# A change to a kernel

A Trainium2 kernel in Tile for eight cores. Each change is traced through the code before it is run; then its result is given, and at the end why.

## The inputs

From the reference program:

~~~python
D_MODEL = 1024
BATCH = 1
SEQ = 1024
DEPTH = 1
HEAD_DIM = 64
SWA_Q_HEADS = 8
SWA_KV_HEADS = 2
SWA_GROUP = SWA_Q_HEADS // SWA_KV_HEADS
WINDOW = 128
SWA_BLOCK = 128
DIFF_HEADS = 4
DIFF_QBLOCK = 128
ROPE_THETA = 10000.0
N_EXPERTS = 32
TOP_K = 4
D_FF = D_MODEL
SWIGLU_LIMIT = 7.0
SWIGLU_ALPHA = 1.702
MOE_BLOCK = 128
RMS_EPS = 1e-5
SWA_Q_W = SWA_Q_HEADS * HEAD_DIM
SWA_KV_W = SWA_KV_HEADS * HEAD_DIM
DIFF_QK_W = DIFF_HEADS * 2 * HEAD_DIM
DIFF_V_W = DIFF_HEADS * 2 * HEAD_DIM
IN_SPLITS = (SWA_Q_W, SWA_KV_W, SWA_KV_W, DIFF_QK_W, DIFF_QK_W, DIFF_V_W, D_MODEL, D_MODEL)
IN_WIDTH = sum(IN_SPLITS)
kernel_name = "hybrid_swa_sink_diffattn_gated_moe"
_drawn_inputs = setup_float32
def setup_float32(seed: int = 0) -> dict:
    key = jax.random.key(0)
    ks = jax.random.split(key, 22)
    n = lambda k, shape, s: jax.random.normal(k, shape, jnp.float32) * s
    L, D, E, F = DEPTH, D_MODEL, N_EXPERTS, D_FF
    return {
        "x": n(ks[0], (BATCH, SEQ, D), 1.0),
        "attn_norm_g": 1.0 + n(ks[1], (L, D), 0.01),
        "w_in": n(ks[2], (L, D, IN_WIDTH), D ** -0.5),
        "b_in": n(ks[3], (L, IN_WIDTH), 0.02),
        "swa_sinks": n(ks[4], (L, SWA_Q_HEADS), 0.5),
        "diff_lambda_q1": n(ks[5], (L, HEAD_DIM), 0.1),
        "diff_lambda_k1": n(ks[6], (L, HEAD_DIM), 0.1),
        "diff_lambda_q2": n(ks[7], (L, HEAD_DIM), 0.1),
        "diff_lambda_k2": n(ks[8], (L, HEAD_DIM), 0.1),
        "diff_subln_g": 1.0 + n(ks[9], (L, 2 * HEAD_DIM), 0.01),
        "w_swa_out": n(ks[10], (L, SWA_Q_W, D), SWA_Q_W ** -0.5),
        "w_diff_out": n(ks[11], (L, DIFF_V_W, D), DIFF_V_W ** -0.5),
        "w_o": n(ks[12], (L, D, D), D ** -0.5),
        "ffn_norm_g": 1.0 + n(ks[13], (L, D), 0.01),
        "router_w": n(ks[14], (L, D, E), D ** -0.5),
        "router_b": n(ks[15], (L, E), 0.01),
        "w1": n(ks[16], (L, E, D, 2 * F), D ** -0.5),
        "b1": n(ks[17], (L, E, 2 * F), 0.01),
        "w2": n(ks[18], (L, E, F, D), F ** -0.5),
        "b2": n(ks[19], (L, E, D), 0.01),
        "final_norm_g": 1.0 + n(ks[20], (D,), 0.01),
    }
def setup_float32(seed=0):
    import zlib
    import numpy as np
    out = dict(_drawn_inputs(seed))
    spreads = {}
    factors = {'swa_sinks': 7.391,
     'diff_lambda_q1': 29.08,
     'diff_subln_g': 7.894,
     'b1': 8.0,
     'b2': 46.537,
     'final_norm_g': 200.0,
     'ffn_norm_g': 2.922,
     'router_b': 8.872}
    for name, (base, spread) in spreads.items():
        noise = np.random.default_rng([zlib.crc32(name.encode()), seed]).standard_normal(out[name].shape)
        drawn = base * np.exp(spread * noise) if base else spread * noise
        out[name] = __import__('jax').numpy.asarray(drawn.astype(out[name].dtype))
    for name, factor in factors.items():
        out[name] = (out[name] * factor).astype(out[name].dtype)
    return out
def setup_inputs():
    return {k: jnp.asarray(v).astype(jnp.bfloat16) for k, v in setup_float32(0).items()}
~~~

## The kernel

This version passes the check below. Parts that the changes do not touch are left out, as marked.

~~~python
import math
import ml_dtypes
import numpy as np
import concourse.bass as bass
from concourse import mybir
F32 = mybir.dt.float32
BF16 = mybir.dt.bfloat16
FP16 = mybir.dt.float16
U32 = mybir.dt.uint32
I32 = mybir.dt.int32
ACT = mybir.ActivationFunctionType
ALU = mybir.AluOpType
AX = mybir.AxisListType
SEQ = 1024
D = 1024
NT = 8
EPS = 1e-5
NE = 8
NEG = -1.0e30
GROUPS = [list(range(8))]
def input_shard_spec():
    ax = ("core_a", "core_b", "hbm")
    return {
        "x": (None, ax, None),
        "w1": (None, ax[:2], None, None),
        "b1": (None, ax[:2], None),
        "w2": (None, ax[:2], ax[2], None),
    }
def _tables():
    pos = np.arange(SEQ, dtype=np.float32)
    inv = 10000.0 ** (-np.arange(0, 64, 2, dtype=np.float32) / 64)
    ang = pos[:, None] * inv[None, :].astype(np.float32)
    c, s = np.cos(ang).T, np.sin(ang).T
    c64 = np.concatenate([c, c], 0)
    s64 = np.concatenate([-s, s], 0)
    tab = np.stack([np.concatenate([c64, c64], 0), np.concatenate([s64, s64], 0)], 1)
    return tab.astype(np.float16)
def _consts():
    i = np.arange(128)
    ident = np.eye(128)
    perm = np.zeros((128, 128))
    for m in range(128):
        g, r = divmod(m, 64)
        perm[g * 64 + (r + 32) % 64, m] = 1.0
    tri = (i[:, None] < i[None, :]).astype(np.float64)
    ones = np.ones((128, 128))
    iota = np.broadcast_to(np.arange(128)[None, :], (128, 128))
    return np.concatenate([ident, perm, tri, ones, iota], 1).astype(np.float16)
def _masks():
    i = np.arange(128)
    mprev = np.where(i[None, :] > i[:, None], 0.0, NEG)
    mcur = np.where(i[None, :] <= i[:, None], 0.0, NEG)
    return np.concatenate([mprev, mcur, mcur.T, mprev.T, np.full((128, 128), NEG)], 1).astype(ml_dtypes.bfloat16)
def _f_consts():
    p = np.arange(128)[:, None]
    thr = np.broadcast_to(np.array([128.0 * j for j in range(NT)] + [1e9])[None, :], (128, NT + 1))
    tokid = np.arange(NT)[None, :] * 128 + p
    return np.concatenate([thr, tokid, p, SEQ + p, -(SEQ + p)], 1).astype(np.float32)
def kernel(tc, ins, outs):
    nc = tc.nc
# ... lines 61 to 69 left out
    hdram = nc.dram_tensor("h_all", [SEQ, D], FP16)
    ydram = nc.dram_tensor("y_part", [SEQ + 128, D], BF16)
    from contextlib import ExitStack
    with ExitStack() as stk:
# ... lines 74 to 78 left out
        def psA():
            return psp[0].tile([128, 1024], F32, name="psA", tag="A", bufs=nbuf["A"])
        def psB():
            return psp[0].tile([128, 1024], FP16, name="psB", tag="B", bufs=nbuf["B"])
        def psB32():
            return psp[0].tile([128, 512], F32, name="psB", tag="B", bufs=nbuf["B"])
        def psC(shape):
            return psp[0].tile(shape, F32, name="psC", tag="C", bufs=nbuf["C"])
        def dep(i, on):
            if on is not None:
                tc.add_manual_dep(i.ins, on.ins.name, mybir.DependencyInfo(mybir.DependencyClass.Sync, mybir.DependencyReason.DATA), reason="prefetch order")
            return i
        fstk = stk.enter_context(ExitStack())
        mp = fstk.enter_context(tc.sbuf_pool(name="mix", bufs=1, side="right"))
# ... lines 93 to 95 left out
        xl = mp.tile([128, D], BF16, name="xl")
        nc.sync.dma_start(out=xl[:], in_=x_d)
        cst = cp.tile([128, 5 * 128], FP16, name="cst")
# ... lines 99 to 102 left out
        ones = cst[:, 384:512]
        iota = cst[:, 512:640]
        gat = ap.tile([128, D], BF16, name="gat")
        nc.scalar.dma_start(out=gat[:], in_=ins["attn_norm_g"][0].partition_broadcast(128))
        def wcols(off, n):
            return w_in[:, bass.ds(off, n)].rearrange("(k p) c -> p k c", p=128)
        wq = ap.tile([128, 8, 128], BF16, name="wq")
        wkk = ap.tile([128, 8, 128], BF16, name="wkk")
        wvg = ap.tile([128, 8, 448], BF16, name="wvg")
# ... lines 112 to 115 left out
        mhalf = cp.tile([128, 8], F32, name="mhalf")
        nc.vector.memset(mhalf[:], -0.5)
        x2 = cp.tile([128, D], F32, name="x2")
        gall = cp.tile([128, NT, 32], F32, name="gall")
        pows = []
        def rstd_of(pool, ssq, n, width, name):
            v = pool.tile([128, width], F32, name=name + "v")
            nc.vector.tensor_scalar(v[:], ssq, 1.0 / n, EPS, op0=ALU.mult, op1=ALU.add)
            r = pool.tile([128, width], F32, name=name + "r")
            pows.append(nc.gpsimd.tensor_tensor(r[:], v[:], mhalf[:, 0:width], op=ALU.pow))
            return r
        sqn = wk.tile([128, D], BF16, name="sqn", tag="sqn", bufs=1)
        ssn = wk.tile([128, 1], F32, name="ssn", tag="ssn", bufs=1)
# ... lines 129 to 131 left out
        bqk = ap.tile([128, 2], BF16, name="bqk")
        bcol = b_in.rearrange("a b -> b a")
        with nc.allow_non_contiguous_dma(reason="tiny bias columns"):
            dep(nc.gpsimd.dma_start(out=bqk[0:64, 0:1], in_=bcol[bass.ds(768 + pid * 64, 64), :]), after_r1)
            dep(nc.gpsimd.dma_start(out=bqk[64:128, 0:1], in_=bcol[bass.ds(pid * 64, 64), :]), after_r1)
            dep(nc.gpsimd.dma_start(out=bqk[0:64, 1:2], in_=bcol[bass.ds(1280 + pid * 64, 64), :]), after_r1)
            dep(nc.gpsimd.dma_start(out=bqk[64:128, 1:2], in_=bcol[bass.ds(512 + (pid // 4) * 64, 64), :]), after_r1)
        bvg = ap.tile([1, 448], BF16, name="bvg")
# ... lines 140 to 143 left out
        hm = ap.tile([128, 8, 128], FP16, name="hm")
        hA = ap.tile([128, NT, 8, 128], FP16, name="hA")
        tp = psB()
        for h in range(2):
            hs = slice(h * 512, (h + 1) * 512)
            xn = wk.tile([128, 512], FP16, name="xn", tag="xn")
# ... lines 150 to 152 left out
            nc.scalar.copy(hm[:].rearrange("p k c -> p (k c)")[:, hs], tp[:, hs])
        with tc.collective(replica_groups=GROUPS, shared_outs=[hA[:]], sems=2) as cc:
            incs = []
            for h in range(2):
# ... lines 157 to 160 left out
        mark = ap.tile([128, 1], FP16, name="mark")
        after_ag = nc.vector.tensor_copy(mark[:], hA[:, 7, 7, 127:128])
        bqf = ap.tile([128, 2], F32, name="bqf")
        dep(nc.vector.tensor_scalar(bqf[:, 0:1], bqk[:, 0:1], 0.125, None, op0=ALU.mult), after_ag)
        dep(nc.vector.tensor_copy(bqf[:, 1:2], bqk[:, 1:2]), after_ag)
        tab = ap.tile([128, 2, SEQ], FP16, name="tab")
# ... lines 167 to 171 left out
        msk = ap.tile([128, 5 * 128], BF16, name="msk")
# ... lines 173 to 176 left out
        sink = ap.tile([128, 1], BF16, name="sink")
        dep(nc.gpsimd.dma_start(out=sink[:], in_=ins["swa_sinks"][0, bass.ds(pid, 1)].partition_broadcast(128)), after_ag)
        lamv = mp.tile([128, 4, 64], BF16, name="lamv")
        for i, k in enumerate(("diff_lambda_q1", "diff_lambda_q2", "diff_lambda_k1", "diff_lambda_k2")):
            dep(nc.gpsimd.dma_start(out=lamv[:, i, :], in_=ins[k][0].partition_broadcast(128)), after_ag)
        fc = cp.tile([128, 2 * NT + 4], F32, name="fc")
# ... lines 183 to 188 left out
        sinkf = ap.tile([128, 1], F32, name="sinkf")
# ... lines 190 to 193 left out
        after = [after_ag]
        def big(**kw):
            i = nc.sync.dma_start(**kw)
            dep(i, pend[-2] if len(pend) >= 2 else after[0])
            pend.append(i)
            return i
        def load_expert(pool, key, slot, row=None, ld=big):
            w1t[key] = pool.tile([128, 8, 1024], BF16, name=f"w1_{key}", tag=f"w1_{slot}")
            w2t[key] = pool.tile([128, 4, 1024], BF16, name=f"w2_{key}", tag=f"w2_{slot}")
# ... lines 203 to 213 left out
        wo = mp.tile([128, 8, D], BF16, name="wo")
        wsd = mp.tile([128, 8, D], BF16, name="wsd")
# ... lines 216 to 219 left out
        gsub = mp.tile([128, 128], BF16, name="gsub")
        dep(nc.gpsimd.dma_start(out=gsub[:], in_=ins["diff_subln_g"][0].partition_broadcast(128)), after_ag)
        gfin = cp.tile([128, D], BF16, name="gfin")
        dep(nc.gpsimd.dma_start(out=gfin[:], in_=ins["final_norm_g"][:].partition_broadcast(128)), after_ag)
        rwb = mp.tile([128, 8, 32], BF16, name="rwb")
        dep(nc.gpsimd.dma_start(out=rwb[:], in_=ins["router_w"][0].rearrange("(k p) c -> p k c", p=128)), after_ag)
        rb = mp.tile([128, 32], BF16, name="rb")
        dep(nc.gpsimd.dma_start(out=rb[:], in_=ins["router_b"][0].partition_broadcast(128)), after_ag)
        zt = ap.tile([128, 1, D], BF16, name="zt")
# ... lines 229 to 240 left out
        for i in range(2):
            pa = pas[i]
            q0 = ap.tile([128, SEQ], FP16, name=f"q0_{i}", tag="q0")
            qr = ap.tile([128, SEQ], FP16, name=f"qr_{i}")
            pr = psA()
            for h in range(2):
# ... lines 247 to 249 left out
                ta = wk.tile([128, 512], FP16, name="ta", tag="ta")
                nc.vector.tensor_tensor(ta[:], q0[:, hs], tab[:, 0, hs], op=ALU.mult)
                tb = wk.tile([128, 512], FP16, name="tb", tag="tb")
                nc.vector.tensor_tensor(tb[:], pr[:, hs], tab[:, 1, hs], op=ALU.mult)
                nc.vector.tensor_tensor(qr[:, hs], ta[:], tb[:], op=ALU.add)
            qk.append(qr)
        qT, kT = qk
        qx = ap.tile([65, SEQ], FP16, name="qx")
        kx = ap.tile([65, SEQ], FP16, name="kx")
# ... lines 259 to 261 left out
        V = ap.tile([128, NT, 194], FP16, name="V")
        nc.gpsimd.memset(V[:, :, 128:129], 1.0)
        nc.gpsimd.memset(V[:, :, 193:194], 1.0)
        sgs = ap.tile([128, NT, 256], FP16, name="sgs")
        sgr = mp.tile([128, NT, 256], FP16, name="sgr")
        lam_init = 0.8 - 0.6 * math.exp(0.0)
        nm = ap.tile([128, 16], F32, name="nm")
        def vg(t):
            pv = psC([128, 448])
            for k in range(8):
                nc.tensor.matmul(pv[:], lhsT=hA[:, t, k, :], rhs=wvg[:, k, :], start=(k == 0), stop=False)
            nc.tensor.matmul(pv[:], lhsT=ones[0:1, :], rhs=bvg[:], start=False, stop=True)
            nc.vector.tensor_copy(V[:, t, 0:128], pv[:, 0:128])
            nc.vector.tensor_copy(V[:, t, 129:193], pv[:, 128:192])
            nc.scalar.activation(sgs[:, t, :], pv[:, 192:448], ACT.Sigmoid)
        def maxima(n):
            kn = (n + 1) * 128
            S = psA()
# ... lines 280 to 297 left out
        for t in range(NT):
            if t + 1 < NT:
                maxima(t + 1)
            vg(t)
        with tc.collective(replica_groups=GROUPS, shared_outs=[sgr[:]], sems=1) as cc:
            (rs_,) = cc.sems
            inc = cc.remote_dma_broadcast_einops(sgr[:], sgs[:], remote_sem=rs_, rearrange="R P S F -> S P R F")
            cc.wait_inc(rs_, inc, acquire=[sgr[:]])
        nmb = ap.tile([128, 16], BF16, name="nmb")
        nmz = ap.tile([128, 8, 65], FP16, name="nmz")
# ... lines 308 to 310 left out
        nmr = ap.tile([1, SEQ], BF16, name="nmr")
# ... lines 312 to 321 left out
        es = ap.tile([128, 8], F32, name="es")
        nc.scalar.activation(es[:], nmb[:, 8:16], ACT.Exp, bias=sinkf[:, 0:1])
        snd = ap.tile([128, NT, 192], FP16, name="snd")
        rcv = mp.tile([128, NT, 192], FP16, name="rcv")
        one1 = ones[0:1, :]
        PT, PT2 = [], []
        for j in range(NT):
            q0_, w_ = j * 128, (NT - j) * 128
            S = psA()
# ... lines 331 to 335 left out
            P = ap.tile([128, w_], FP16, name=f"PT{j}")
# ... lines 337 to 343 left out
            P = ap.tile([128, w2_], FP16, name=f"PS{j}")
# ... lines 345 to 354 left out
            if u == 1:
                nn = slice(n - 1, n + 1)
                den = wk.tile([128, 2, 2], F32, name="den", tag="den")
                nc.vector.tensor_copy(den[:, :, 0], po[:, :, 128])
                nc.vector.tensor_tensor(den[:, :, 1], po[:, :, 193], es[:, nn], op=ALU.add)
                nc.vector.reciprocal(den[:], den[:])
                nc.vector.tensor_tensor(snd[:, nn, 0:128], po[:, :, 0:128], den[:, :, 0:1].to_broadcast([128, 2, 128]), op=ALU.mult)
                nc.vector.tensor_tensor(snd[:, nn, 128:192], po[:, :, 129:193], den[:, :, 1:2].to_broadcast([128, 2, 64]), op=ALU.mult)
        with tc.collective(replica_groups=GROUPS, shared_outs=[rcv[:]], sems=1) as cc:
            (rs_,) = cc.sems
            inc = cc.remote_dma_broadcast_einops(rcv[:], snd[:], remote_sem=rs_, rearrange="R P S F -> S P R F")
# ... lines 366 to 371 left out
        mark2 = mq.tile([128, 1], FP16, name="mark2")
        after_a2a = nc.vector.tensor_copy(mark2[:], rcv[:, 7, 191:192])
        gff = mq.tile([128, D], BF16, name="gff")
        dep(nc.gpsimd.dma_start(out=gff[:], in_=ins["ffn_norm_g"][0].partition_broadcast(128)), after_a2a)
        b1r = mq.tile([NE, 1024], BF16, name="b1r")
        for i in range(2):
            dep(nc.gpsimd.dma_start(out=b1r[:, i * 512 : (i + 1) * 512], in_=ins["b1"][0][:, bass.ds(i * 1024 + half * 512, 512)]), after_a2a)
        b2s = mq.tile([32, D], BF16, name="b2s")
        dep(nc.gpsimd.dma_start(out=b2s[:], in_=ins["b2"][0]), after_a2a)
        wp2a = stk.enter_context(tc.sbuf_pool(name="wexp3", bufs=1, reuse_waits="tile"))
        after[0] = after_a2a
# ... lines 383 to 385 left out
        lp = mq.tile([128, 2, 64], F32, name="lp")
        nc.vector.tensor_tensor(lp[:], lamv[:, 0:2, :], lamv[:, 2:4, :], op=ALU.mult)
        ls = mq.tile([128, 2], F32, name="ls")
        nc.vector.tensor_reduce(ls[:], lp[:], axis=AX.X, op=ALU.add)
        le = mq.tile([128, 2], F32, name="le")
        nc.scalar.activation(le[:], ls[:], ACT.Exp)
        nlam = mq.tile([128, 1], F32, name="nlam")
        nc.vector.tensor_tensor(nlam[:], le[:, 1:2], le[:, 0:1], op=ALU.subtract)
        nc.vector.tensor_scalar(nlam[:], nlam[:], -lam_init, None, op0=ALU.add)
        gs8 = mq.tile([128, 128], F32, name="gs8")
        nc.vector.tensor_scalar(gs8[:], gsub[:], 1.0 - lam_init, None, op0=ALU.mult)
        b1f = cp.tile([128, 8, NE], F32, name="b1f")
        b1h = mq.tile([NE, 1024], F32, name="b1h")
        nc.vector.tensor_copy(b1h[:], b1r[:])
        identf = mq.tile([NE, NE], F32, name="identf")
        nc.vector.tensor_copy(identf[:], ident[0:NE, 0:NE])
        tpb = psA()
        for j in range(8):
            nc.tensor.transpose(tpb[:, j * NE : (j + 1) * NE], b1h[:, j * 128 : (j + 1) * 128], identf[:])
        nc.vector.tensor_copy(b1f[:].rearrange("p j e -> p (j e)"), tpb[:, 0 : 8 * NE])
        nc.vector.tensor_scalar(b1f[:, 4:8, :], b1f[:, 4:8, :], 1.0, None, op0=ALU.add)
        rd = rcv[:].rearrange("p (h c) f -> p h c f", c=2)
        ob = mq.tile([128, 4, 128], F32, name="ob")
        nc.vector.scalar_tensor_tensor(ob[:], rd[:, :, 1, 0:128], nlam[:, 0:1], rd[:, :, 0, 0:128], op0=ALU.mult, op1=ALU.add)
        osw = mq.tile([128, 512], FP16, name="osw")
        nc.vector.tensor_copy(osw[:].rearrange("p (r f) -> p r f", r=8), rcv[:, :, 128:192])
        obq = mq.tile([128, 128], F32, name="obq", tag="obq", bufs=2)
        oss = mq.tile([128, 4], F32, name="oss")
        for h in range(4):
            nc.scalar.activation(obq[:], ob[:, h, :], ACT.Square, accum_out=oss[:, h : h + 1])
        orr = rstd_of(mq, oss[:], 128, 4, "on")
        obn = mq.tile([128, 4, 128], FP16, name="obn")
        for h in range(4):
            nc.vector.scalar_tensor_tensor(obn[:, h, :], ob[:, h, :], orr[:, h : h + 1], gs8[:], op0=ALU.mult, op1=ALU.mult)
        tp = psB()
        for j in range(4):
            nc.tensor.transpose(tp[:, j * 128 : (j + 1) * 128], osw[:, j * 128 : (j + 1) * 128], ident)
        oT = mq.tile([128, 1024], FP16, name="oT")
        nc.scalar.copy(oT[:, 0:512], tp[:, 0:512])
        tp = psB()
        for j in range(4):
            nc.tensor.transpose(tp[:, j * 128 : (j + 1) * 128], obn[:, j, :], ident)
        nc.scalar.copy(oT[:, 512:1024], tp[:, 0:512])
        mT = mq.tile([128, 1024], FP16, name="mT")
        for h in range(2):
            hs = slice(h * 512, (h + 1) * 512)
            rr_ = slice(4 * h, 4 * h + 4)
            pya = psA()
            for i in range(2):
                for k in range(4):
                    nc.tensor.matmul(pya[:, i * 512 : (i + 1) * 512], lhsT=oT[:, i * 512 + k * 128 : i * 512 + (k + 1) * 128], rhs=wsd[:, 4 * i + k, hs], start=(k == 0), stop=(k == 3))
            m1 = mq.tile([128, 4, 128], F32, name="m1", tag="m1", bufs=2)
            nc.vector.tensor_tensor(m1[:], pya[:, 0:512].rearrange("p (r f) -> p r f", r=4), sgr[:, rr_, 0:128], op=ALU.mult)
            m2 = mq.tile([128, 4, 128], F32, name="m2", tag="m2", bufs=2)
            nc.vector.tensor_tensor(m2[:], pya[:, 512:1024].rearrange("p (r f) -> p r f", r=4), sgr[:, rr_, 128:256], op=ALU.mult)
            mb_ = mq.tile([128, 4, 128], FP16, name="mb_", tag="mb_", bufs=2)
            nc.vector.tensor_tensor(mb_[:], m1[:], m2[:], op=ALU.add)
            tp = psB()
            for k in range(4):
                nc.tensor.transpose(tp[:, k * 128 : (k + 1) * 128], mb_[:, k, :], ident)
            nc.scalar.copy(mT[:, hs], tp[:, 0:512])
        po = psA()
        ss2 = mq.tile([128, 2], F32, name="ss2")
        sq = mq.tile([128, D], BF16, name="sq")
        for h in range(2):
            hs = slice(h * 512, (h + 1) * 512)
            for k in range(8):
                nc.tensor.matmul(po[:, hs], lhsT=mT[:, k * 128 : (k + 1) * 128], rhs=wo[:, k, hs], start=(k == 0), stop=(k == 7))
            nc.vector.tensor_tensor(x2[:, hs], po[:, hs], xl[:, hs], op=ALU.add)
            nc.scalar.activation(sq[:, hs], x2[:, hs], ACT.Square, accum_out=ss2[:, h : h + 1])
        ssx = mq.tile([128, 1], F32, name="ssx")
        nc.vector.tensor_tensor(ssx[:], ss2[:, 0:1], ss2[:, 1:2], op=ALU.add)
        r2 = rstd_of(mq, ssx[:], D, 1, "n2")
        h2b = mq.tile([128, D], FP16, name="h2b")
        h2T = mq.tile([128, D], FP16, name="h2T")
        pl = psC([128, 32])
        tp = psB()
        for h in range(2):
            hs = slice(h * 512, (h + 1) * 512)
            nc.vector.scalar_tensor_tensor(h2b[:, hs], x2[:, hs], r2[:, 0:1], gff[:, hs], op0=ALU.mult, op1=ALU.mult)
            for k in range(4 * h, 4 * h + 4):
                nc.tensor.transpose(tp[:, k * 128 : (k + 1) * 128], h2b[:, k * 128 : (k + 1) * 128], ident)
            nc.scalar.copy(h2T[:, hs], tp[:, hs])
        for k in range(8):
            nc.tensor.matmul(pl[:], lhsT=h2T[:, k * 128 : (k + 1) * 128], rhs=rwb[:, k, :], start=(k == 0), stop=(k == 7))
        lg = mq.tile([128, 32], F32, name="lg")
        nc.vector.tensor_tensor(lg[:], pl[:], rb[:], op=ALU.add)
        t8 = mq.tile([128, 8], F32, name="t8")
        nc.vector.max(t8[:], lg[:])
        nmx = mq.tile([128, 1], F32, name="nmx")
        nc.vector.tensor_scalar(nmx[:], t8[:, 0:1], -1.0, None, op0=ALU.mult)
        ex = mq.tile([128, 32], F32, name="ex")
        nc.scalar.activation(ex[:], lg[:], ACT.Exp, bias=nmx[:, 0:1])
        em = mq.tile([128, 32], F32, name="em")
        es4 = mq.tile([128, 1], F32, name="es4")
        nc.vector.scalar_tensor_tensor(em[:], lg[:], t8[:, 3:4], ex[:], op0=ALU.is_ge, op1=ALU.mult, accum_out=es4[:])
        re4 = mq.tile([128, 1], F32, name="re4")
        nc.vector.reciprocal(re4[:], es4[:])
        G = mq.tile([128, 32], F32, name="G")
        nc.vector.tensor_scalar(G[:], em[:], re4[:, 0:1], None, op0=ALU.mult)
        with tc.collective(replica_groups=GROUPS, shared_outs=[gall[:], hdram[:, :]], sems=2) as cc:
            sa, sb = cc.sems
            ib = cc.remote_dma_broadcast_einops(hdram[:, :], h2b[:], remote_sem=sb, repeat="R p f -> S (R p) f")
            ia = cc.remote_dma_broadcast_einops(gall[:], G[:], remote_sem=sa, repeat="R p f -> S p R f")
            cc.wait_inc(sa, ia, acquire=[gall[:]])
            cc.wait_inc(sb, ib, acquire=[hdram[:, :]])
        Gb = mq.tile([128, 32], FP16, name="Gb")
        nc.vector.tensor_copy(Gb[:], G[:])
        tpg = psB()
        nc.tensor.transpose(tpg[0:32, 0:128], Gb[:], ident)
        GT = mq.tile([32, 128], FP16, name="GT")
        nc.vector.tensor_copy(GT[:], tpg[0:32, 0:128])
        pb = psA()
        for h in range(2):
            nc.tensor.matmul(pb[:, h * 512 : (h + 1) * 512], lhsT=GT[:], rhs=b2s[:, h * 512 : (h + 1) * 512], start=True, stop=True)
        nc.vector.tensor_tensor(x2[:], x2[:], pb[:], op=ALU.add)
        fstk.close()
        wp2 = stk.enter_context(tc.sbuf_pool(name="wexp2", bufs=1, reuse_waits="tile"))
        mstk = stk.enter_context(ExitStack())
        dp = mstk.enter_context(tc.sbuf_pool(name="disp", bufs=1))
        mk = mstk.enter_context(tc.sbuf_pool(name="moe", bufs=2))
        pstk.close()
        psp[0] = pstk.enter_context(tc.psum_pool(name="psm", bufs=2))
        nbuf.update(A=1, C=4)
        g4 = dp.tile([128, NE, NT], F32, name="g4")
        nc.vector.tensor_copy(g4[:], gall[:, :, bass.ds((pid // 2) * NE, NE)].rearrange("p t e -> p e t"))
        mb = dp.tile([128, NE, NT], FP16, name="mb")
        nc.vector.tensor_scalar(mb[:], g4[:], 0.0, None, op0=ALU.is_gt)
        pp = psC([128, NE, NT])
        nc.tensor.matmul(pp[:], lhsT=tri, rhs=mb[:], start=True, stop=False)
        for kt in range(NT - 1):
            n = NT - 1 - kt
            nc.tensor.matmul(pp[:, :, kt + 1 :], lhsT=ones, rhs=mb[:, :, kt : kt + 1].to_broadcast([128, NE, n]), start=False, stop=(kt == NT - 2))
        pc = psC([128, NE])
        for kt in range(NT):
            nc.tensor.matmul(pc[:], lhsT=ones, rhs=mb[:, :, kt], start=(kt == 0), stop=(kt == NT - 1))
        cnt = dp.tile([128, NE], F32, name="cnt")
        posm = dp.tile([128, NE, NT], F32, name="posm")
        ge = dp.tile([128, NE, NT, NT + 1], F32, name="ge")
        bsum = dp.tile([128, NE, NT], F32, name="bsum")
        rr = dp.tile([128, NE, NT], F32, name="rr")
        boh = dp.tile([128, NE, NT, NT], F32, name="boh")
        bv2 = dp.tile([128, NE, NT, NT, 2], FP16, name="bv2")
        idxf = dp.tile([128, NE, NT], F32, name="idxf")
        idxd = dp.tile([128, NE, NT], F32, name="idxd")
        gate = dp.tile([128, NE, NT], F32, name="gate")
        idxg = dp.tile([128, NE, 2], U32, name="idxg")
        idxs = dp.tile([128, NE, 2], U32, name="idxs")
        val = dp.tile([128, NE, NT], F32, name="val")
        rb_ = dp.tile([128, NT], F32, name="rb_")
        def prep(e0, e1):
            ne = e1 - e0
            es = slice(e0, e1)
            nk = ne * NT
            def fl(t):
                return t[:, es].rearrange("p e t -> p (e t)")
            nc.vector.scalar_tensor_tensor(posm[:, es], pp[:, es], 1.0, mb[:, es], op0=ALU.add, op1=ALU.mult)
            nc.vector.tensor_scalar(posm[:, es], posm[:, es], -1.0, None, op0=ALU.add)
            gev = ge[:, es].rearrange("p e t b -> p (e t) b")
            nc.vector.tensor_tensor(gev, fl(posm).unsqueeze(2).to_broadcast([128, nk, NT + 1]), thr.unsqueeze(1).to_broadcast([128, nk, NT + 1]), op=ALU.is_ge)
            nc.vector.tensor_reduce(fl(bsum), gev[:, :, 1:NT], axis=AX.X, op=ALU.add)
            nc.vector.scalar_tensor_tensor(fl(rr), fl(bsum), -128.0, fl(posm), op0=ALU.mult, op1=ALU.add)
            bo = boh[:, es].rearrange("p e t b -> p (e t) b")
            nc.vector.tensor_tensor(bo, gev[:, :, 0:NT], gev[:, :, 1 : NT + 1], op=ALU.subtract)
            for e in range(e0, e1):
                nc.vector.tensor_tensor(bv2[:, e, :, :, 0], boh[:, e], tokid.unsqueeze(2).to_broadcast([128, NT, NT]), op=ALU.mult)
            nc.vector.tensor_tensor(bv2[:, es].rearrange("p e t b v -> p (e t) b v")[:, :, :, 1], bo, fl(g4).unsqueeze(2).to_broadcast([128, nk, NT]), op=ALU.mult)
        def index(e, eng):
            roh = mk.tile([128, NT, 128], FP16, name="roh", tag="roh")
            for kt in range(NT):
                eng.tensor_scalar(roh[:, kt, :], iota, rr[:, e, kt : kt + 1], None, op0=ALU.is_equal)
            pi = psC([128, NT, 2])
            for kt in range(NT):
                nc.tensor.matmul(pi[:], lhsT=roh[:, kt, :], rhs=bv2[:, e, kt], start=(kt == 0), stop=(kt == NT - 1))
            nc.vector.tensor_copy(idxg[:, e, :], pi[:, 0:2, 0])
            nc.vector.tensor_copy(idxf[:, e, :], pi[:, :, 0])
            nc.vector.tensor_tensor(idxd[:, e, :], pi[:, :, 0], val[:, e, :], op=ALU.add)
            nc.vector.tensor_copy(idxs[:, e, :], idxd[:, e, 0:2])
            nc.vector.tensor_copy(gate[:, e, :], pi[:, :, 1])
        last_g = [None]
        def gather(ix, tag="xg", bufs=2):
            xgt = mk.tile([128, D], FP16, name="xgt", tag=tag, bufs=bufs)
            last_g[0] = nc.gpsimd.indirect_dma_start(
                out=xgt[:], out_offset=None, in_=hdram[:, :],
                in_offset=bass.IndirectOffsetOnAxis(ap=ix, axis=0),
            )
            return xgt
        def up(xgt, tag, bufs=2):
            xT = mk.tile([128, 8, 128], FP16, name="xT", tag=tag, bufs=bufs)
            tp = psB()
            for k in range(8):
                nc.tensor.transpose(tp[:, k * 128 : (k + 1) * 128], xgt[:, k * 128 : (k + 1) * 128], ident)
            nc.scalar.copy(xT[:].rearrange("p k c -> p (k c)"), tp[:])
            return xT
        def first(key, b1v, xT):
            aT = mk.tile([128, 4, 128], FP16, name="aT", tag="aT")
            for j in range(4):
                pg = psC([128, 2, 128])
                for i in range(2):
                    for k in range(8):
                        nc.tensor.matmul(pg[:, i, :], lhsT=w1t[key][:, k, i * 512 + j * 128 : i * 512 + (j + 1) * 128], rhs=xT[:, k, :], start=(k == 0), stop=(k == 7))
                gc = mk.tile([128, 128], F32, name="gc", tag="gc")
                nc.vector.tensor_scalar(gc[:], pg[:, 0, :], b1v(j), 7.0, op0=ALU.add, op1=ALU.min)
                sgm = mk.tile([128, 128], F32, name="sgm", tag="sgm")
                nc.scalar.activation(sgm[:], gc[:], ACT.Sigmoid, scale=1.702)
                ud = mk.tile([128, 128], F32, name="ud", tag="ud")
                nc.vector.tensor_scalar(ud[:], pg[:, 1, :], b1v(4 + j), 8.0, op0=ALU.add, op1=ALU.min)
                tt = mk.tile([128, 128], F32, name="tt", tag="tt")
                nc.vector.scalar_tensor_tensor(tt[:], ud[:], -6.0, gc[:], op0=ALU.max, op1=ALU.mult)
                nc.vector.tensor_tensor(aT[:, j, :], tt[:], sgm[:], op=ALU.mult)
            return aT
        def second(key, aT, gcol, icol):
            py = psA()
            for k in range(4):
                for h in range(2):
                    nc.tensor.matmul(py[:, h * 512 : (h + 1) * 512], lhsT=aT[:, k, :], rhs=w2t[key][:, k, h * 512 : (h + 1) * 512], start=(k == 0), stop=(k == 3))
            ys = mk.tile([128, D], BF16, name="ys", tag="ys")
            nc.scalar.mul(ys[:, 0:512], py[:, 0:512], gcol)
            nc.vector.tensor_scalar(ys[:, 512:1024], py[:, 512:1024], gcol, None, op0=ALU.mult)
            nc.gpsimd.indirect_dma_start(
                out=ydram[:, :],
                out_offset=bass.IndirectOffsetOnAxis(ap=icol, axis=0),
                in_=ys[:],
                in_offset=None,
                compute_op=ALU.add,
            )
        xg = {}
        def pre(e, b):
            xg[e, b] = gather(idxg[:, e, b : b + 1], f"xg{b}")
            return last_g[0]
        with tc.manual_schedule(engines={mybir.EngineType.PE}):
            prep(0, 1)
            nc.vector.tensor_copy(cnt[:], pc[:])
            nc.vector.tensor_scalar(rb_[:], thr[:, 0:NT], prow[:, 0:1], None, op0=ALU.add)
            nc.vector.tensor_tensor(val[:], cnt[:].unsqueeze(2).to_broadcast([128, NE, NT]), rb_[:].unsqueeze(1).to_broadcast([128, NE, NT]), op=ALU.is_gt)
            nc.vector.tensor_scalar(val[:], val[:], ndum[:, 0:1], dum[:, 0:1], op0=ALU.mult, op1=ALU.add)
            index(0, nc.vector)
            pre(0, 0)
            pre(0, 1)
            prep(1, 2)
            index(1, nc.vector)
            pre(1, 0)
            after[0] = pre(1, 1)
            pend.clear()
            for e in range(4, 6):
                load_expert(wp2, e, e)
            jb = dp.tile([128, NE, NT], F32, name="jb")
            nc.vector.tensor_tensor(jb[:], cnt[:].unsqueeze(2).to_broadcast([128, NE, NT]), thr[:, 0:NT].unsqueeze(1).to_broadcast([128, NE, NT]), op=ALU.is_gt)
            nbi = dp.tile([128, NE], I32, name="nbi")
            nc.vector.tensor_copy(nbi[:], jb[:, :, 1])
            two = [nc.values_load(nbi[0:1, e : e + 1], min_val=0, max_val=1) for e in range(NE)]
            xT0 = up(xg[0, 0], "xT0")
            NB2 = NT - 2
            NJ = NE * NB2
            ordm = dp.tile([128, NJ], F32, name="ordm")
            eov = dp.tile([128, NE, NB2], F32, name="eov")
            nc.vector.tensor_copy(eov[:], iota[:, 0:NE].unsqueeze(2).to_broadcast([128, NE, NB2]))
            act = dp.tile([128, NJ], F32, name="act")
            nc.vector.tensor_copy(act[:].rearrange("p (e b) -> p e b", e=NE), jb[:, :, 2:NT])
            novi = dp.tile([128, 1], I32, name="novi")
            def order():
                cur = act
                sft = 1
                while sft < NJ:
                    nx = dp.tile([128, NJ], F32, name=f"cum{sft}")
                    nc.vector.tensor_copy(nx[:, 0:sft], cur[:, 0:sft])
                    nc.vector.tensor_tensor(nx[:, sft:], cur[:, sft:], cur[:, 0 : NJ - sft], op=ALU.add)
                    cur = nx
                    sft *= 2
                nc.vector.tensor_tensor(ordm[:], cur[:], act[:], op=ALU.mult)
                nc.vector.tensor_scalar(ordm[:], ordm[:], -1.0, None, op0=ALU.add)
                nc.vector.tensor_copy(novi[:], cur[:, NJ - 1 : NJ])
            om = ordm[:].rearrange("p (e b) -> p e b", e=NE)
            def item_e(o, tag):
                t = dp.tile([128, 4], F32, name=f"it{tag}", tag=f"it{tag}")
                junk = dp.tile([128, NE, NB2], F32, name=f"jk{tag}", tag="jk")
                nc.vector.scalar_tensor_tensor(junk[:], om, o, eov[:], op0=ALU.is_equal, op1=ALU.mult, accum_out=t[:, 0:1])
                u = dp.tile([128, 3], U32, name=f"iu{tag}", tag=f"iu{tag}")
                nc.vector.tensor_copy(u[:, 0:1], t[:, 0:1])
                er = nc.values_load(u[0:1, 0:1].bitcast(I32), engines=(mybir.EngineType.SP,), min_val=0, max_val=NE - 1)
                return t, u, er
            def item(o, tag, t, u):
                for i, tab in enumerate((idxf[:, :, 2:NT], idxd[:, :, 2:NT], gate[:, :, 2:NT])):
                    junk = dp.tile([128, NE, NB2], F32, name=f"jk{tag}", tag="jk")
                    nc.vector.scalar_tensor_tensor(junk[:], om, o, tab, op0=ALU.is_equal, op1=ALU.mult, accum_out=t[:, i + 1 : i + 2])
                nc.vector.tensor_copy(u[:, 1:3], t[:, 1:3])
                sel = dp.tile([128, NE], F32, name=f"is{tag}", tag="is")
                nc.vector.tensor_scalar(sel[:], eov[:, :, 0], t[:, 0:1], None, op0=ALU.is_equal)
                bm = dp.tile([128, 8, NE], F32, name=f"ib{tag}", tag="ib")
                nc.vector.tensor_tensor(bm[:], b1f[:], sel[:].unsqueeze(1).to_broadcast([128, 8, NE]), op=ALU.mult)
                bo = dp.tile([128, 8], F32, name=f"io{tag}", tag=f"io{tag}")
                nc.vector.tensor_reduce(bo[:], bm[:], axis=AX.X, op=ALU.add)
                return bo
            NO = 4
            def slot_pool(sl):
                return wp if sl < 3 else (wp2a if sl == 3 else wp2)
            xo, its = {}, {}
            for e in range(NE):
                if e == 0:
                    order()
                if e == 1:
                    ites = [item_e(float(o), str(o)) for o in range(NO)]
                if e == 6:
                    for o in range(NO):
                        t, u, er = ites[o]
                        its[o] = t, u, item(float(o), str(o), t, u)
                aT = first(e, lambda j: b1f[:, j, e : e + 1], xT0)
                xT1 = up(xg[e, 1], "xT1")
                if e + 2 < NE:
                    prep(e + 2, e + 3)
                    index(e + 2, nc.vector)
                if e + 1 < NE:
                    xT0 = up(xg[e + 1, 0], "xT0")
                if e + 2 < NE:
                    pre(e + 2, 0)
                    pre(e + 2, 1)
                if e >= NE - 2:
                    o = e - NE + 2
                    xo[o] = gather(its[o][1][:, 1:2], f"xg{o % 2}")
                second(e, aT, gate[:, e, 0:1], idxs[:, e, 0:1])
                with tc.If(two[e] > 0):
                    aT = first(e, lambda j: b1f[:, j, e : e + 1], xT1)
                    second(e, aT, gate[:, e, 1:2], idxs[:, e, 1:2])
                if e < 2:
                    load_expert(wp, 6 + e, e)
                elif e < 2 + NO:
                    load_expert(slot_pool(e), f"o{e - 2}", e, row=ites[e - 2][2])
            xTo = up(xo[0], "xT0")
            nov = nc.values_load(novi[0:1, 0:1], min_val=0, max_val=NJ)
            def over(o, xT):
                key = f"o{o}"
                t, u, bo = its[o]
                if o + 2 < NO:
                    xo[o + 2] = gather(its[o + 2][1][:, 1:2], f"xg{o % 2}")
                aT = first(key, lambda j: bo[:, j : j + 1], xT)
                xn_ = up(xo[o + 1], f"xT{(o + 1) % 2}") if o + 1 < NO else None
                second(key, aT, t[:, 3:4], u[:, 2:3])
                with tc.If(nov > o + 1):
                    if o + 1 < NO:
                        over(o + 1, xn_)
                    else:
                        ctr = dp.tile([128, 1], F32, name="ctr")
                        nc.vector.memset(ctr[:], float(NO))
                        with tc.For_i(NO, nov, 1) as i:
                            t, u, er = item_e(ctr[:, 0:1], "l")
                            bo = item(ctr[:, 0:1], "l", t, u)
                            nc.vector.tensor_scalar(ctr[:], ctr[:], 1.0, None, op0=ALU.add)
                            load_expert(wp, "ol", 0, row=er, ld=nc.sync.dma_start)
                            aT = first("ol", lambda j: bo[:, j : j + 1], up(gather(u[:, 1:2], "roh"), "xTl", 1))
                            second("ol", aT, t[:, 3:4], u[:, 2:3])
            with tc.If(nov > 0):
                over(0, xTo)
        mstk.close()
        ep = stk.enter_context(tc.sbuf_pool(name="fin", bufs=1))
        identb = ep.tile([128, 128], BF16, name="identb")
        nc.vector.tensor_copy(identb[:], ident)
        yr = [ep.tile([128, NT, 512], BF16, name=f"yr{h}") for h in range(2)]
        with tc.collective(replica_groups=GROUPS, shared_outs=[yr[0][:], yr[1][:]], shared_ins=[ydram[0:SEQ, :]], sems=2) as cc:
            incs = []
            for h in range(2):
                incs.append(cc.remote_dma_broadcast_einops(yr[h][:], ydram[0:SEQ, h * 512 : (h + 1) * 512], remote_sem=cc.sems[h], rearrange="R (S p) f -> S p R f"))
            cc.wait_inc(cc.sems[0], incs[0], acquire=[yr[0][:]])
            cc.wait_inc(cc.sems[1], incs[1], acquire=[yr[1][:]], acquire_for_writing=[ydram[0:SEQ, :]])
        sq = ep.tile([128, D], BF16, name="sqf")
        ss3 = ep.tile([128, 2], F32, name="ss3")
        py = psA()
        for h in range(2):
            hs = slice(h * 512, (h + 1) * 512)
            for r in range(NT):
                nc.tensor.matmul(py[:, hs], lhsT=identb[:], rhs=yr[h][:, r, :], start=(r == 0), stop=(r == NT - 1))
            nc.vector.tensor_tensor(x2[:, hs], x2[:, hs], py[:, hs], op=ALU.add)
            nc.scalar.activation(sq[:, hs], x2[:, hs], ACT.Square, accum_out=ss3[:, h : h + 1])
        ssy = ep.tile([128, 1], F32, name="ssy")
        nc.vector.tensor_tensor(ssy[:], ss3[:, 0:1], ss3[:, 1:2], op=ALU.add)
        r3 = rstd_of(ep, ssy[:], D, 1, "n3")
        fo = [ep.tile([128, 512], BF16, name=f"fo{h}") for h in range(2)]
        fall = [ep.tile([128, NT, 512], BF16, name=f"fall{h}") for h in range(2)]
        for h in range(2):
            hs = slice(h * 512, (h + 1) * 512)
            nc.vector.scalar_tensor_tensor(fo[h][:], x2[:, hs], r3[:, 0:1], gfin[:, hs], op0=ALU.mult, op1=ALU.mult)
        with tc.collective(replica_groups=GROUPS, shared_outs=[fall[0][:], fall[1][:]], sems=2) as cc:
            incs = [cc.remote_dma_broadcast_einops(fall[h][:], fo[h][:], remote_sem=cc.sems[h], repeat="R p f -> S p R f") for h in range(2)]
            for h in range(2):
                cc.wait_inc(cc.sems[h], incs[h], acquire=[fall[h][:]])
        for h in range(2):
            nc.sync.dma_start(out=out[0].rearrange("(r p) f -> p r f", p=128)[:, :, h * 512 : (h + 1) * 512], in_=fall[h][:])
~~~

## The check

Each version is built for the chip and then run in the instruction-level simulator with its race detector on. The run must end, and the outputs must be finite and agree with the reference within bounds. A version can fail by a data race, a semaphore race, a deadlock, NaN or inf, wrong values, a read of memory that it has not written, or a refusal by the build. The simulator fills memory that was never written with NaN and refuses most reads of bytes that still belong to an earlier tile. Tile gives a tile its slot at its first write; tiles of one tag take their slots in the order in which the code first writes them, while other ready work may be reordered; a deadlock over slots is found when the kernel is built. The race detector takes semaphore waits and drains, with what follows from them, as order. Queue order serves between TensorE's matmuls and transposes, except in the row-tile case below; on another engine it does not order a compute instruction's write after an earlier compute instruction's read, whatever the distance. It also counts as data races, when nothing orders them, two engines on one PSUM bank and 32-partition quadrant, reads included; two matmuls from different row tiles of one tiling mode into one bank and quadrant; and two Pool instructions in which different Q7 cores both read or both write the same 16 partitions, the cores being counted from each operand's start partition. A wait on an engine's compute instruction covers its earlier compute instructions. Most reads of SBUF or PSUM bytes last written under another tensor's name are refused, padding included.

## Change 1, to the kernel above

~~~diff
--- before.py
+++ after.py
@@ -539,8 +539,6 @@
             nk = ne * NT
             def fl(t):
                 return t[:, es].rearrange("p e t -> p (e t)")
-            nc.vector.scalar_tensor_tensor(posm[:, es], pp[:, es], 1.0, mb[:, es], op0=ALU.add, op1=ALU.mult)
-            nc.vector.tensor_scalar(posm[:, es], posm[:, es], -1.0, None, op0=ALU.add)
             gev = ge[:, es].rearrange("p e t b -> p (e t) b")
             nc.vector.tensor_tensor(gev, fl(posm).unsqueeze(2).to_broadcast([128, nk, NT + 1]), thr.unsqueeze(1).to_broadcast([128, nk, NT + 1]), op=ALU.is_ge)
             nc.vector.tensor_reduce(fl(bsum), gev[:, :, 1:NT], axis=AX.X, op=ALU.add)
@@ -550,10 +548,13 @@
             for e in range(e0, e1):
                 nc.vector.tensor_tensor(bv2[:, e, :, :, 0], boh[:, e], tokid.unsqueeze(2).to_broadcast([128, NT, NT]), op=ALU.mult)
             nc.vector.tensor_tensor(bv2[:, es].rearrange("p e t b v -> p (e t) b v")[:, :, :, 1], bo, fl(g4).unsqueeze(2).to_broadcast([128, nk, NT]), op=ALU.mult)
-        def index(e, eng):
+        def onehot(e):
+            prep(e, e + 1)
             roh = mk.tile([128, NT, 128], FP16, name="roh", tag="roh")
             for kt in range(NT):
-                eng.tensor_scalar(roh[:, kt, :], iota, rr[:, e, kt : kt + 1], None, op0=ALU.is_equal)
+                nc.vector.tensor_scalar(roh[:, kt, :], iota, rr[:, e, kt : kt + 1], None, op0=ALU.is_equal)
+            return roh
+        def index(e, roh):
             pi = psC([128, NT, 2])
             for kt in range(NT):
                 nc.tensor.matmul(pi[:], lhsT=roh[:, kt, :], rhs=bv2[:, e, kt], start=(kt == 0), stop=(kt == NT - 1))
@@ -613,17 +614,19 @@
         def pre(e, b):
             xg[e, b] = gather(idxg[:, e, b : b + 1], f"xg{b}")
             return last_g[0]
-        with tc.manual_schedule(engines={mybir.EngineType.PE}):
-            prep(0, 1)
+        with tc.manual_schedule(engines={mybir.EngineType.PE, mybir.EngineType.DVE, mybir.EngineType.Activation, mybir.EngineType.Pool}):
+            nc.vector.scalar_tensor_tensor(posm[:], pp[:], 1.0, mb[:], op0=ALU.add, op1=ALU.mult)
+            nc.vector.tensor_scalar(posm[:], posm[:], -1.0, None, op0=ALU.add)
+            ro = {0: onehot(0)}
             nc.vector.tensor_copy(cnt[:], pc[:])
             nc.vector.tensor_scalar(rb_[:], thr[:, 0:NT], prow[:, 0:1], None, op0=ALU.add)
             nc.vector.tensor_tensor(val[:], cnt[:].unsqueeze(2).to_broadcast([128, NE, NT]), rb_[:].unsqueeze(1).to_broadcast([128, NE, NT]), op=ALU.is_gt)
             nc.vector.tensor_scalar(val[:], val[:], ndum[:, 0:1], dum[:, 0:1], op0=ALU.mult, op1=ALU.add)
-            index(0, nc.vector)
+            index(0, ro[0])
             pre(0, 0)
             pre(0, 1)
-            prep(1, 2)
-            index(1, nc.vector)
+            ro[1] = onehot(1)
+            index(1, ro[1])
             pre(1, 0)
             after[0] = pre(1, 1)
             pend.clear()
@@ -635,6 +638,7 @@
             nc.vector.tensor_copy(nbi[:], jb[:, :, 1])
             two = [nc.values_load(nbi[0:1, e : e + 1], min_val=0, max_val=1) for e in range(NE)]
             xT0 = up(xg[0, 0], "xT0")
+            ro[2] = onehot(2)
             NB2 = NT - 2
             NJ = NE * NB2
             ordm = dp.tile([128, NJ], F32, name="ordm")
@@ -681,10 +685,6 @@
                 return wp if sl < 3 else (wp2a if sl == 3 else wp2)
             xo, its = {}, {}
             for e in range(NE):
-                if e == 0:
-                    order()
-                if e == 1:
-                    ites = [item_e(float(o), str(o)) for o in range(NO)]
                 if e == 6:
                     for o in range(NO):
                         t, u, er = ites[o]
@@ -692,17 +692,21 @@
                 aT = first(e, lambda j: b1f[:, j, e : e + 1], xT0)
                 xT1 = up(xg[e, 1], "xT1")
                 if e + 2 < NE:
-                    prep(e + 2, e + 3)
-                    index(e + 2, nc.vector)
+                    index(e + 2, ro[e + 2])
+                    pre(e + 2, 0)
+                    pre(e + 2, 1)
                 if e + 1 < NE:
                     xT0 = up(xg[e + 1, 0], "xT0")
-                if e + 2 < NE:
-                    pre(e + 2, 0)
-                    pre(e + 2, 1)
                 if e >= NE - 2:
                     o = e - NE + 2
                     xo[o] = gather(its[o][1][:, 1:2], f"xg{o % 2}")
                 second(e, aT, gate[:, e, 0:1], idxs[:, e, 0:1])
+                if e == 0:
+                    order()
+                if e == 1:
+                    ites = [item_e(float(o), str(o)) for o in range(NO)]
+                if e + 3 < NE:
+                    ro[e + 3] = onehot(e + 3)
                 with tc.If(two[e] > 0):
                     aT = first(e, lambda j: b1f[:, j, e : e + 1], xT1)
                     second(e, aT, gate[:, e, 1:2], idxs[:, e, 1:2])
~~~

### Trace

1. Hunks, in the diff's order.
- `prep`: the two `posm` lines leave the per-expert helper. Touches `posm` (dp, [128,8,8] F32), `pp` (PSUM tag C) and `mb`.
- `onehot(e)` is new: it calls `prep(e, e + 1)` and fills a `roh` tile (mk, tag "roh", bufs 2). `index(e, roh)` keeps the `pi` matmuls and copies.
- `manual_schedule` now names PE, DVE, Activation and Pool. Both `posm` lines run once over all experts, and `ro[0]`, `ro[1]` come from `onehot`.
- `ro[2] = onehot(2)` is added before the loop, after `up(xg[0, 0], "xT0")`.
- Loop head: `order()` and the `ites` line are removed.
- Loop body: `index(e + 2, ro[e + 2])`, then both `pre` calls, then `up(xg[e + 1, 0])`. After `second`: `order()` at e=0, `ites` at e=1, `ro[e + 3] = onehot(e + 3)`.

2. Does the whole-tile `posm` write precede every reader, with legal operands? `nc.vector.scalar_tensor_tensor(posm[:], pp[:], 1.0, mb[:], ...)` has one PSUM tensor input, `pp`, and one SBUF input, `mb`. That respects the limit of one PSUM tensor input for a VectorE instruction which the Trainium skill states under PSUM. The shapes are all [128,8,8]. `pp` is completed by `stop=(kt == NT - 2)` before the block, and all of `mb` is written by the `is_gt` line. The first reader of `posm` is `gev` in `prep(0,1)`, later in the code. The values equal the per-expert slices, since both operations are elementwise. The last read of `pp` is now here, so its bank is released earlier than before.

3. Is `ro` complete for every `index`? Before the loop the keys are 0, 1 and 2. At e=0 `index(2, ro[2])` runs and then `ro[3]` is made; at e=3 `index(5, ro[5])` and then `ro[6]`; at e=4 `index(6, ro[6])` and then `ro[7]`; at e=5 `index(7, ro[7])` and nothing is made, since 8 < 8 is false. At e=6 and 7 `e + 2 < NE` is false. Experts 0 to 7 each get exactly one `prep`, so `rr[:, e]` and `bv2[:, e]` are both written before the matmuls on `bv2[:, e, kt]`. No key is missing and no slice is unwritten.

4. With four engines in code order, a slot cycle can arise if a new tile's first write precedes, in code, the last access of the tile whose slot it needs. Tag "roh", 2 slots: `ro[2]` needs the slot of `ro[0]`, last read by the `pi` matmuls of `index(0)`, which stand earlier. `ro[3]` comes after `index(1)`; `ro[4]`, at the end of e=1, needs `ro[2]`, read by `index(2)` at e=0. `ro[7]` at e=4 needs `ro[5]`, read at e=3. The overflow loop's `gather(u[:, 1:2], "roh")` has 2048 bytes per partition, like [128,8,128] FP16, and comes after all of them. Every release lies ahead of the need.

5. Gather tags "xg0" and "xg1", 2 slots each. The moved lines run `pre(2,0)` before `up(xg[1,0])` at e=0: is a slot free? `xg[0,0]` was read by `up(xg[0, 0], "xT0")` before the loop, so `xg[2,0]` takes its slot while `xg[1,0]` is still waiting. `pre(2,1)` takes the slot of `xg[0,1]`, read by `xT1 = up(xg[e, 1], "xT1")` two statements earlier. At e=3, `pre(5,0)` needs `xg[3,0]`, read at the end of e=2's preparation. At e=6, `xo[0]` on "xg0" needs `xg[6,0]`, read at e=5. At e=7, `xo[1]` on "xg1" needs `xg[6,1]`, read at e=6. The later `xo[2]` needs `xg[7,0]`, read at e=6. The swap therefore needs no slot still in use.

6. The remaining rotating tags. "xT0" (2): the next one is made after `first(e, ..., xT0)`. "xT1" (2): tile e is last read in `If(two[e])`, and tile e+2 is made two trips later. "aT" (2): each is consumed by the following `second`. `gc`, `sgm`, `ud`, `tt` and `ys` are consumed locally. PSUM A has one slot, used by `py` in `second` and drained to `ys` on the spot. PSUM C has four: `pp`, `pc`, `pi` of 0, `pi` of 1, then `pi` and `pg`. `pp` is read at the top, `pc` by the `cnt` copy before `index(0)` reads `pi`, and each `pi` by its five copies. Between `onehot(e + 3)` and `index(e + 3)` no C tile is open. B tiles are copied out in `up`. No tag has a late reader.

7. Can the forced order close a cycle across engines? Take e=0: PE issues `first(0)`, the transposes of `xg[0,1]`, the `pi` matmuls of `index(2)`, the transposes of `xg[1,0]`, then `second(0)`. DVE issues the `first(0)` operations, the five copies of `index(2)`, the half of `ys`, `order()`, `onehot(3)`. ACT issues the sigmoids, the `xT1` copy, the `xT0` copy, its half of `ys`. Pool issues `pre(2,0)`, `pre(2,1)`, the scatter. Each data wait points to an earlier statement: `pre(2,0)` on `idxg[:, 2]`, that copy on `pi`, `pi` on `ro[2]` made before the loop. With steps 4 to 6 the slot waits also point backwards, so the four orders are consistent.

8. SP stays outside the set. Does the move of `ites` break it? `er = nc.values_load(...)` on SP is now made after `second(1)`; its first use is `load_expert(slot_pool(2), "o0", 2, row=ites[0][2])` at the end of e=2. `load_expert` is partly left out, but its printed `row` argument is made by then. Expert 6 reloads tag w1_0 at the end of e=0, after `If(two[0])` has read key 0, and its first reader is `first(6)`. SP may stall on `pend[-2]`, an earlier DMA, or on `after[0] = pre(1, 1)`, an early Pool instruction that needs only `index(1)`. For the loads of experts 4 to 7, neither waits on the moved `er`.

9. `order()` now stands after `second(0)`. Its input `act` is written before the loop; `ordm` is next read in `item_e` at e=1, and `novi` by `nov` after the loop. `item` at e=6 reads `idxf[:, :, 2:NT]` over all experts, and `index(7)` ran at e=5. `its[0]` exists before the gather at e=6. The reads stay behind their writes.

10. Does forcing the order lose waits? For reused slots and for `posm` to `ge`, accesses are still tracked, and `manual_schedule` is already applied to PE with the `If` and `For_i` bodies inside. The Trainium skill says the DRAIN does not make a VectorE read-after-write safe, so the added DVE neighbours do need semaphores: second `posm` line after the first, `roh` after `rr`. These are ordinary tile accesses for which Tile generates the waits. The printed lines contain no manual semaphore or suppressed dependency here.

11. Races on new neighbours. `onehot(e + 3)` writes `ge`, `bsum`, `rr`, `boh` and `bv2` only at index e+3, while the open `index` readers use other indices. `roh` is written by DVE and read by PE from SBUF, a tracked pair. The earlier whole-`pp` read touches its own bank, since two live tiles share none. Scatters into `ydram` keep their relative order on Pool, and the gathers read `hdram`, which nothing in the block writes. No new tile or size is added, so the space is unchanged.

12. Weighing: no certain fault was found. The riskiest new access is the gather `pre(e + 2, 1)` into the slot of `xg[e, 1]` under a fixed Pool and PE order; the line that closes it is `xT1 = up(xg[e, 1], "xT1")`, which stands before it. Next is the third `roh` tile against two slots, closed by the matmuls of `index(0, ro[0])`. The residual doubt is how the builder treats three more engines under `manual_schedule`, a deadlock at build being the likeliest form. The forecast is a pass.

Verdict before the run: it passes the check (chance of passing: 84 in 100).

### Result

The version passed the check.

## Why change 1 passed

A near version deadlocked:

~~~text
concourse.bass_interp.DeadlockException: Deadlock detected!
Tile psC_1461 (needed by I-1459, BassTileConditionalBlock from kernel.py::710) is waiting for a slot of tag 'C' of pool 'psm' (bufs=4); only 1 of that tag's slots is held (by psC_975), but this control-flow block can't start until as many are free as its body uses.
Tile w1_6_1580 (needed by I-1582, InstDMACopy from kernel.py::196) is waiting for a slot of tag 'w1_0' of pool 'wexp' (bufs=1); all of that tag's slots are held by w1_0_218.
If the tiles on a line above must be live at the same time, raise bufs= for their tag or give some of them another tag.
[cut]
~~~

From that version to this one:

~~~diff
--- before.py
+++ after.py
@@ -540,6 +540,4 @@
             def fl(t):
                 return t[:, es].rearrange("p e t -> p (e t)")
-            nc.vector.scalar_tensor_tensor(posm[:, es], pp[:, es], 1.0, mb[:, es], op0=ALU.add, op1=ALU.mult)
-            nc.vector.tensor_scalar(posm[:, es], posm[:, es], -1.0, None, op0=ALU.add)
             gev = ge[:, es].rearrange("p e t b -> p (e t) b")
             nc.vector.tensor_tensor(gev, fl(posm).unsqueeze(2).to_broadcast([128, nk, NT + 1]), thr.unsqueeze(1).to_broadcast([128, nk, NT + 1]), op=ALU.is_ge)
@@ -618,4 +616,6 @@
             return last_g[0]
         with tc.manual_schedule(engines={mybir.EngineType.PE, mybir.EngineType.DVE, mybir.EngineType.Activation, mybir.EngineType.Pool}):
+            nc.vector.scalar_tensor_tensor(posm[:], pp[:], 1.0, mb[:], op0=ALU.add, op1=ALU.mult)
+            nc.vector.tensor_scalar(posm[:], posm[:], -1.0, None, op0=ALU.add)
             ro = {0: onehot(0)}
             nc.vector.tensor_copy(cnt[:], pc[:])
~~~

The fragile place is `with tc.If(two[e] > 0)`. Its arm calls `first`, which makes four `psC` tiles, and tag C has four slots (`nbuf.update(A=1, C=4)`). The message states the rule: the control-flow block cannot start until as many slots are free as its body uses. So no C tile may stay live across an arm.

This version reads all of `pp` in `posm[:], pp[:], 1.0, mb[:]` at the top of the scheduled block. `pc` goes to `cnt` soon after, and each `pi` is copied out inside `index`. Four slots can then be freed at each arm.

In the near version `prep(e, e + 1)` read `pp[:, es]`. With DVE held to code order, the reads for experts 4 to 7 stand after `If(two[0])`, in `onehot(e + 3)` at e=1 to 4. `pp` keeps a slot, three remain, and the block needs four. The message does not say which variable `psC_975` is, but it must be `pp`: every other `psC` tile that pool `psm` has made before that arm has its last read before it. `w1_6` waits on `w1_0_218`, which the arm for expert 0 must still read, so that line follows from the first.

The starting kernel had the same per-slice reads, but scheduled only PE manually, so DVE could likely run `prep` earlier.

On a chip. No chip run of this version is shown, and a pass in the simulator leaves that open.

The trace in hindsight. Steps 2 ("released earlier than before") and 6 ("`pp` is read at the top") reached the deciding line, but no step tested the arm's demand for four free C slots.

False words:
- Step 5, "two statements earlier": `pre(2,0)` and `index` lie between, so three.
- Step 6, "its five copies": four instructions read `pi`; `idxs` reads `idxd`. Step 7's "five copies" are four copies and one add.
- Step 6, "no C tile is open": the arm and `first(e + 1)` each open four `pg` tiles there.
- Step 8, "needs only `index(1)`": the gather also reads `hdram`.
- Step 2, "first reader of `posm`": the in-place `tensor_scalar` reads it first.

Step 8 leaned on the partly left-out `load_expert`. The pass settles step 12's doubt about build deadlock.

To carry over. When more engines are put in code order around a Tile If, count the slots of each tag that the arm's new tiles need, and check that the tiles of that tag made earlier whose last access does not stand before the arm in that order leave that many free.
